# A change to a kernel

A Trainium2 kernel in raw Bass. Each change is traced through the code before it is run; then its result is given, and at the end why.

## The inputs

From the reference program:

~~~python
D_MODEL = 1024
BATCH = 1
SEQ = 512
DEPTH = 1
DEC_BATCH = 1
DEC_SEQ = 32
PAST_LEN = 512
CHUNK = 64
HEAD_DIM = 64
A_HEADS = 8
A_KV = 2
A_GROUP = A_HEADS // A_KV
WINDOW = 128
WIN_CHUNKS = WINDOW // CHUNK
BAND = (WIN_CHUNKS + 1) * CHUNK
B_HEADS = 8
B_KV = 2
B_GROUP = B_HEADS // B_KV
IDX_HEADS = 8
IDX_DIM = 64
TOPK_MAX = 256
Q_BLOCK = 128
N_BUCKETS = 32
MAX_DIST = 128
PLE_DIM = 256
N_GROUPS = 4
EXP_PER_GROUP = 8
N_EXPERTS = N_GROUPS * EXP_PER_GROUP
TOP_K_IN_GROUP = 2
D_EXPERT = 512
MOE_BLOCK = 128
EPS = 1e-6
ATTN_SCALE = HEAD_DIM ** -0.5
IDX_SCALE = IDX_DIM ** -0.5
IDX_HEAD_SCALE = IDX_HEADS ** -0.5
A_Q_W = A_HEADS * HEAD_DIM
A_KV_W = A_KV * HEAD_DIM
B_Q_W = B_HEADS * HEAD_DIM
B_KV_W = B_KV * HEAD_DIM
IDX_Q_W = IDX_HEADS * IDX_DIM
IN_WIDTHS = (A_Q_W, A_KV_W, A_KV_W, B_Q_W, B_KV_W, B_KV_W, IDX_Q_W, IDX_DIM, IDX_HEADS, D_MODEL, D_MODEL)
IN_SPLITS = tuple(int(v) for v in np.cumsum(IN_WIDTHS)[:-1])
IN_W = int(sum(IN_WIDTHS))
~~~

The reference program's inputs, by name, type and shape:

~~~text
x_prompt: float32 [1, 512, 1024]
x_sample: float32 [1, 32, 1024]
cache_win_k: float32 [1, 1, 128, 2, 64]
cache_win_v: float32 [1, 1, 128, 2, 64]
cache_k: float32 [1, 1, 512, 2, 64]
cache_v: float32 [1, 1, 512, 2, 64]
cache_idx_k: float32 [1, 1, 512, 64]
p_prompt: float32 [1, 1, 512, 256]
p_sample: float32 [1, 1, 32, 256]
rel_bias: float32 [32, 16]
g_attn: float32 [1, 1024]
w_in: float32 [1, 1024, 4168]
attn_sink: float32 [1, 8]
w_branch_a: float32 [1, 512, 1024]
w_branch_b: float32 [1, 512, 1024]
w_out: float32 [1, 1024, 1024]
g_ffn: float32 [1, 1024]
w_group: float32 [1, 1024, 4]
b_group: float32 [1, 4]
w_router: float32 [1, 1024, 32]
b_router: float32 [1, 32]
w_up: float32 [1, 32, 1024, 512]
w_gate: float32 [1, 32, 1024, 512]
w_down: float32 [1, 32, 512, 1024]
g_ple: float32 [1, 1024]
w_ple_gate: float32 [1, 1024, 1024]
w_ple: float32 [1, 256, 1024]
g_final: float32 [1024]
~~~

## The kernel

This version passes the check below. Parts that the changes do not touch are left out, as marked.

~~~python
from contextlib import ExitStack
import math
import numpy as np
import concourse.bass as bass
from concourse import mybir
F32 = mybir.dt.float32
BF16 = mybir.dt.bfloat16
F32R = mybir.dt.float32r
I32 = mybir.dt.int32
U32 = mybir.dt.uint32
ALU = mybir.AluOpType
ACT = mybir.ActivationFunctionType
AX = mybir.AxisListType.X
P = 128
D = 1024
KD = D // P
NP = 512
NS = 32
NT = NP + NS
# ... lines 20 to 23 left out
PAST = 512
CHUNK = 64
HD = 64
HEADS = 8
KV = 2
HG = HEADS // KV
WIN = 128
TOPK_P = min(256, NP // 4)
TOPK_S = min(256, (PAST + NS) // 4)
# ... lines 33 to 40 left out
QW = 256
CHUNKS = 2 * D // QW
EPS = 1e-6
BIG = -1e37
OUT = -3.0e38
TAKEN = -3.4e38
# ... lines 47 to 49 left out
OVER = 2 * NT // BLK
# ... lines 51 to 57 left out
assert BODIES * BODY == PAIRS - 1 and 2 * BODY % PLACES == 0
# ... lines 59 to 82 left out
class Use:
    def __init__(self, slot, fill, by, out, before):
        self.slot, self.fill, self.by, self.out, self.before = slot, fill, by, out, before
def ring(uses, slots):
    said, done, order = {}, {}, []
    for n, (name, by) in enumerate(uses):
        done[by] = done.get(by, 0) + 1
        before = (order[n - slots].by, order[n - slots].out) if n >= slots else None
        said[name] = Use(n % slots, n + 1, by, done[by], before)
# ... lines 92 to 94 left out
BLOCKS = [1, 2, 3, 's']
WIDE, WIDE_DONE = ring(
    [(('xT', t), 'dve') for t in range(TILES)] + [(('iq', m), 'act') for m in range(4)]
    + [(('ikT', s), 'dve') for s in 'ps']
    + [(('dots', b, h), 'act') for b in BLOCKS for h in range(HEADS)]
    + [(('kbT', s), 'act') for s in 'ps'] + [(('kaT', s), 'act') for s in 'ps']
# ... lines 101 to 104 left out
UNITS, GROUP_OF, GROUP_UNITS, SET_OF, SET_LAST = [], [], [], [], []
for _br in 'ab':
    for _b in [0, 1, 2, 3, 's']:
        GROUP_UNITS.append([])
        for _j in range(KV if _b == 's' else HEADS):
            GROUP_UNITS[-1].append(len(UNITS))
            GROUP_OF.append(len(GROUP_UNITS) - 1)
            if _j % 4 == 0:
                SET_LAST.append(None)
            SET_OF.append(len(SET_LAST) - 1)
# ... lines 115 to 120 stand in the diff
    return (P if b == 0 else 2 * P) if br == 'a' else P * (b + 1)
LATE, LATE_DONE = ring(
    [((k + g, m), 'act' if k == 'g' else 'dve') for g in 'ab' for m in range(KD) for k in 'gb']
    + [(x, 'dve') for x in [('out', 0), ('out', 1), ('hT', 0), ('out', 2), ('hT', 1), ('out', 3), ('hT', 2),
                            ('out', 4), ('hT', 3), ('lgT', 0), ('hT', 4), ('lgT', 1)]]
    + [('logits', 'dve'), ('ranks', 'dve')], 4)
LAST, LAST_DONE = ring([(('pT', 0), 'act'), (('pT', 1), 'act'), (('pp', 0), 'act'), (('pp', 1), 'act'), (('pp', 2), 'act'),
# ... lines 128 to 133 stand in the diff
        _program(nc, A, ctx)
def _program(nc, A, ctx):
    free_from = [(nc.sbuf_base + 31) // 32 * 32]
    twins = {}
    def twin(v, stage, lo, hi):
        t = nc.alloc_sbuf_tensor_at(name=f"{v.name}_{stage}_{lo}", shape=[P, hi - lo], dtype=F32R,
                                    offset=address[v.name] + 4 * lo)
        twins.setdefault((v.name, stage), []).append((lo, hi, t))
# ... lines 142 to 147 left out
    def rounded(v, stage="merge"):
        at = v.offset - v.offset // v.ap[0][0] * v.ap[0][0]
        for lo, hi, t in twins[(v.tensor.name, stage)]:
            if lo <= at < hi:
                return bass.AP(tensor=t, offset=v.offset // v.ap[0][0] * (hi - lo) + at - lo,
                               ap=[[hi - lo, v.ap[0][1]]] + [list(x) for x in v.ap[1:]])
    def sem(name):
        return ctx.enter_context(nc.semaphore(name))
    x_nat = sb("x_nat", [P, TILES, D])
    hT = sb("hT", [P, KD, PAD])
    xf = sb("xf", [P, TILES, D])
# ... lines 159 to 161 left out
    before = sb("before", [P, P], BF16)
# ... lines 163 to 168 left out
    stat = sb("stat", [P, 4, 10, HEADS])
# ... lines 170 to 173 left out
    assert free_from[0] <= nc.sbuf_usable_end
    for v in (hT, xf):
        for stage in ("merge", "gate"):
            twin(v, stage, 0, 5 * D)
    for lo, hi in ((0, 24), (24, 32.5), (32.5, 56.5), (56.5, 73.5), (80, 97), (97.5, 106), (106.25, 114.25), (115, 139)):
        twin(arena, "merge", int(lo * 256), int(hi * 256))
    for lo, hi in ((0, 16), (16, 24), (24, 32), (32.5, 40.5), (40.5, 48.5), (80, 97.5), (97.5, 115)):
        twin(arena, "front", int(lo * 256), int(hi * 256))
    for lo, hi in ((48, 80), (96, 128), (128, 136)):
        twin(arena, "gate", lo * 256, hi * 256)
    def at(kb, dims, dt=F32):
        n = int(np.prod(dims)) * (2 if dt == BF16 else 4) // 4
        lo = int(kb * 256)
        assert lo + n <= 35700
        v = arena[:, lo:lo + n]
        v = v.bitcast(dt) if dt != F32 else v
        names = "abcd"[:len(dims)]
        if len(dims) == 1:
            return v
        return v.rearrange(f"p ({' '.join(names)}) -> p {' '.join(names)}",
                           **{k: d for k, d in zip(names[1:], dims[1:])})
# ... lines 195 to 201 left out
    kbT = at(64, [NP + PAST + NS])
    ikT = at(68.5, [NP + PAST + NS])
    msk = at(73, [P + 256 + 384 + 512 + PAST + NS], BF16)
# ... lines 205 to 211 stand in the diff
    pr = [at(131 + 2.125 * k, [PAST + NS]) for k in range(3)]
    zero = at(135, [D])
    tab = at(124, [DIST])
    tab2 = at(125.5, [DIST])
    tabp = at(127, [3, DIST], BF16)
    onehot = at(115, [DIST])
    relb = at(117, [16])
# ... lines 219 to 224 stand in the diff
    def q_hi(dst, m, k):
        return dst[:, plane(2 * m + k), 0:512].rearrange("p (c n) -> p c n", c=4)
    kv = x_nat[:, :, :].rearrange("p t n -> p (t n)")
# ... lines 228 to 235 left out
    xff = xf[:, :, :].rearrange("p t n -> p (t n)")
    oT = [xff[:, 0:4 * NT].rearrange("p (h n) -> p h n", h=4), xff[:, 4 * NT:8 * NT].rearrange("p (h n) -> p h n", h=4)]
# ... lines 238 to 241 left out
    hT_hi = at(80, [KD, NT])
    oT_hi = [at(24, [4, NT]), at(97.5, [4, NT])]
    mT = at(56.5, [KD, NT])
    mT_hi = [oT_hi[0][:, m, :] for m in range(4)] + [at(88.25, [4, NT])[:, m, :] for m in range(4)]
    sg = [at(74, [NT]), at(76.25, [NT])]
# ... lines 247 to 256 left out
    rt_gm, rt_km, rt_m1, rt_e21, rt_valid = (rt([TILES, 1]) for _ in range(5))
    rt_el, rt_k8 = rt([TILES, PER]), rt([TILES, PER])
    rt_oh = [rt([TILES, PER]) for _ in range(2)]
    rt_pick = [rt([TILES, EXPERTS]) for _ in range(2)]
    rt_rank, rt_thr, rt_e64, rt_step = rt([PER]), rt([PER]), rt([EXPERTS]), rt([OVER])
    rt_pos, rt_cmp, rt_slot = rt([TILES + 1, EXPERTS]), rt([EXPERTS, PER]), rt([TILES, 2])
    rt_nov, rt_end, rt_d, rt_zero = (rt([EXPERTS]) for _ in range(4))
# ... lines 264 to 267 left out
    assert rt_at[0] <= 139 * 256
# ... lines 269 to 285 left out
    pT = at(80, [2, NT])
    x3n = [at(84.5, [D]), at(88.5, [D])]
    h3_hi = [at(128, [KD, P]), at(132, [KD, P])]
# ... lines 289 to 294 stand in the diff
        return w[lo:hi].rearrange("p (a n) -> p a n", a=2)[:, :, 0:HALF]
    ys = nc.dram_tensor("expert_rows", [SLOTS, D], F32, kind="Internal").ap()
    toep_d = nc.dram_tensor("toeplitz", [3, 16, P, DIST], BF16, kind="Internal").ap()
# ... lines 298 to 305 left out
    f_high, f_split, f_restored, sw_high, sw_split = (sem(n) for n in
        ["f_high", "f_split", "f_restored", "sw_high", "sw_split"])
# ... lines 308 to 313 left out
    tabp_ready = sem("tabp_ready")
    relu_ready, relu_used = sem("relu_ready"), sem("relu_used")
    masks_ready, toep_ready = sem("masks_ready"), sem("toep_ready")
# ... lines 317 to 324 stand in the diff
    m_high, m_split, w_o_high, w_o_split = sem("m_high"), sem("m_split"), sem("w_o_high"), sem("w_o_split")
    w_o_in, p_in, w_pl_in = sem("w_o_in"), sem("p_in"), sem("w_pl_in")
    x_again = sem("x_again")
# ... lines 328 to 352 left out
    def _(sp):
# ... lines 354 to 358 left out
        for n, g in enumerate(['g_attn', 'g_ffn', 'g_ple']):
# ... lines 360 to 368 left out
        for by, count in NORMS[-2:]:
            sp.wait_ge(xn_ready[by], count)
# ... lines 371 to 385 left out
        for hh in range(HG):
            for r in range(3):
                load(toep_s[32 * hh:32 * hh + NS, r],
                     bass.AP(tensor=toep_d.tensor, offset=toep_d[0].offset + (16 * r + hh) * P * DIST + P,
                             ap=[[DIST - 1, NS], [HG * P * DIST, 4], [1, WIN + NS]]), toep_in)
        def load_chunk(q):
            k, col = q % 2, q % 4 * QW
            load(c_gate[k], w_in[:, :, (C_GA, C_GB)[q // 4] + col:(C_GA, C_GB)[q // 4] + col + QW], chunk_in[k])
            for g in range(KV):
                load(c_br[k][g * HD:(g + 1) * HD], A[('w_branch_a', 'w_branch_b')[q // 4]][0].rearrange(
                    "(g h d) n -> g d h n", g=KV, h=HG)[g][:, :, col:col + QW], chunk_in[k])
        sp.wait_ge(wide_full, WIDE[('qa', 3)].fill)
        load_chunk(0)
        sp.wait_ge(ot_out, len(GROUP_UNITS))
# ... lines 400 to 455 left out
    def _(pool):
        n = [0]
        def link(ins):
            n[0] += 1
            ins.then_inc(pool_step, 1)
            pool.wait_ge(pool_step, n[0])
        link(pool.memset(ident[:, :], 0.0))
        link(pool.affine_select(out=ident[:, :], in_=ident[:, :], compare_op=ALU.not_equal, fill=1.0, base=0,
                                pattern=[[-1, P]], channel_multiplier=1))
        link(pool.memset(onesb[:, :], 1.0))
        link(pool.tensor_copy(identb[:, :], ident[:, :]))
        link(pool.affine_select(out=before[:, :], in_=onesb[:, :], compare_op=ALU.is_gt, fill=0.0, base=0,
                                pattern=[[1, P]], channel_multiplier=-1))
# ... lines 469 to 486 left out
        for c in range(KD):
            pool.wait_ge(f_high, c + 1)
            low(hT[:, c, 0:NT], hT_f[:, c, :]).then_inc(f_split, 1)
        for part, (v, br) in enumerate(((slab_kvb, 'b'), (slab_kva, 'a'))):
            pool.wait_ge(sw_high, part + 1)
            low(v, kv_hi[br], "front").then_inc(sw_split, 1)
        def query_weights_low(first, s, dst):
            for m in range(4):
                pool.wait_ge(sw_high, first + m)
# ... lines 496 to 508 left out
        for q, dst in (('qb', qb), ('qa', qx)):
            for m in range(4):
                pool.wait_ge(wide_full, WIDE[(q, m)].fill)
                for h in (2 * m, 2 * m + 1):
                    lo = (1 - h // HG) * HD
                    link(pool.memset(dst[lo:lo + HD, plane(h), :], 0.0))
        pool.sem_inc(q_clean, 1)
        for c in range(KD):
            pool.tensor_tensor(hT[:, c, 0:NT], rounded(hT[:, c, 0:NT]).bitcast(F32), rounded(hT_f[:, c, :]).bitcast(F32),
                               ALU.add).then_inc(f_restored, 1)
        for c in range(KD):
            pool.wait_ge(h_high, c + 1)
            low(hT[:, c, 0:NT], hT_hi[:, c, :]).then_inc(h_split, 1)
# ... lines 522 to 540 left out
    def _(pe):
# ... lines 542 to 558 left out
        for t in range(TILES):
# ... lines 560 to 562 left out
            for c in range(KD):
                mm = pe.transpose(w[:, c, 0:r], xf[0:r, t, c:D:KD], ident[0:r, 0:r])
# ... lines 565 to 567 left out
        pe.matmul(ps[0:16, 6, 0:DIST], relb[0:BUCKETS, :], onehot[0:BUCKETS, :], start=True, stop=True)\
# ... lines 569 to 575 left out
        for t in range(TILES):
            slot = open_slot(NARROW, ('ikw', t), narrow_out)
            by_token(ps[:, 6 + slot, :], slab_ikw, IKW, t).then_inc(narrow_full, 1)
# ... lines 579 to 587 left out
        pe.transpose(w[:, PAST:PAST + NS], ik_n[0:NS, 4, :], ident[0:NS, 0:NS]).then_inc(wide_full, 1)
        pe.wait_ge(wide_out['act'], WIDE[('iq', 3)].out)
        pe.wait_ge(wide_out['dve'], WIDE[('ikT', 's')].out)
        for b in BLOCKS:
            for h in range(HEADS):
                w = wide(open_slot(WIDE, ('dots', b, h), wide_out))
                if b == 's':
                    pe.matmul(w[0:NS, 0:PAST], qx[:, h, NP:NT], ikT[:, NP:NP + PAST], start=True, stop=True)
                    mm = pe.matmul(w[0:NS, PAST:PAST + NS], qx[:, h, NP:NT], ikT[:, NP + PAST:NP + PAST + NS],
# ... lines 597 to 601 left out
        for br, s, c_k, kv_n in (('b', slab_kvb, cb_k, kv_b), ('a', slab_kva, None, kv_a)):
            pe.wait_ge(sw_split, 'ba'.index(br) + 1)
            for t in range(TILES):
                slot = open_slot(NARROW, ('kv' + br, t), narrow_out)
                for c in range(KD):
                    for k, (st, mv) in enumerate(((hT_f, kv_hi[br]), (hT_f, s), (hT, kv_hi[br]))):
                        mm = pe.matmul(ps[0:ROWS[t], 6 + slot, 0:256], rounded(st[:, c, tok(t)]),
# ... lines 609 to 616 left out
            past = PAST if br == 'b' else WIN
# ... lines 618 to 620 left out
        for n, (q, s, dst) in enumerate((('qb', slab[0], qb), ('qa', slab[1], qx))):
            for m in range(4):
                w = wide(open_slot(WIDE, (q, m), wide_out))
                pe.wait_ge(sw_split, 3 + 4 * n + m)
                for c in range(KD):
                    hi, lo = q_hi(dst, m, c // 4)[:, c % 4, :], s[:, c, m * P:(m + 1) * P]
                    for k, (st, mv) in enumerate(((hi, hT_f), (hi, hT), (lo, hT_f))):
# ... lines 628 to 631 left out
                mm.then_inc(wide_full, 1)
        for by in ('dve', 'act'):
            pe.wait_ge(wide_out[by], WIDE_DONE[by])
# ... lines 635 to 648 stand in the diff
                hi = min(n, lo + 512)
                if b == 's':
                    for hh in range(HG):
                        pe.matmul(w[32 * hh:32 * hh + NS, lo:hi], q[:, 2 * hh + j, NP:NT], kT[:, NP + lo:NP + hi],
                                  start=True, stop=False)
                else:
                    k0 = P * (b + 1) - n
                    pe.matmul(w[:, lo:hi], q[:, j, tok(b)], kT[:, k0 + lo:k0 + hi], start=True, stop=False)
            wb = WIN + NS if b == 's' else min(n, TW)
            for r in range(3):
                if b == 's':
                    tp = toep_s[:, r, 2 * (br == 'b') + j, :]
                else:
                    hd = HEADS * (br == 'b') + (j % 2) * HG + j // 2
                    tp = toep[:, r, hd, TW - wb:TW]
                cuts = sorted({n - wb, n} | {c for c in (512,) if n - wb < c < n})
                for lo, hi in zip(cuts, cuts[1:]):
                    mm = pe.matmul(w[:, lo:hi], identb[:, :], tp[:, lo - (n - wb):hi - (n - wb)], start=False,
                                   stop=br == 'a' and r == 2)
            if br == 'b':
                m0, _ = MSK[b]
                for lo in range(0, n, 512):
# ... lines 671 to 685 stand in the diff
                m = min(P, n - k * P)
                mm = pe.transpose(w[0:m, off + k * P:off + (k + 1) * P], pr[u % 3][:, k * P:k * P + m], ident[:, :])
            mm.then_inc(pt_full, 1)
# ... lines 689 to 695 stand in the diff
            tiles = (n + P - 1) // P
            for k in range(tiles):
                m = min(P, n - k * P)
                for h in range(KV):
                    if b != 's':
                        v, rhs = kv_n[:, b + 1 - tiles + k, P:2 * P], pT_sb[k2][:, h, k].rearrange("p a n -> p (a n)")
                        cols = slice(j // 4 * 2 * P, (j // 4 + 1) * 2 * P)
                    else:
                        v, rhs = (c_v[k] if m == P else kv_n[0:m, 4, P:2 * P]), pT_s[k2][0:m, h, k]
                        cols = slice(0, P)
# ... lines 706 to 715 stand in the diff
                weigh(u - 3)
        def three(w, hi, lo, cols, x_hi, x_lo, planes):
            for c in range(planes):
                for k, (st, mv) in enumerate(((hi, x_hi), (hi, x_lo), (lo, x_hi))):
# ... lines 720 to 724 left out
        pe.wait_ge(ot_out, len(GROUP_UNITS))
# ... lines 726 to 741 left out
        def out_rows(t):
            w = wide(open_slot(LATE, ('out', t), late_out))
            for q in range(4):
                if t == 0:
                    pe.wait_ge(w_o_split, q + 1)
                for m in range(KD):
                    if t == 0 and q == 0:
                        pe.wait_ge(m_split, m + 1)
                    for k, (st, mv) in enumerate(((mT_hi[m], w_o_hi[q]), (mT_hi[m], w_o[q]), (mT[:, m, :], w_o_hi[q]))):
# ... lines 751 to 764 left out
        def logits_turned(part, lo, hi):
            w = wide(open_slot(LATE, ('lgT', part), late_out))
            pe.wait_ge(late_out['dve'], LATE[('hT', hi // P - 1)].out)
            for c in range(KD):
                mm = pe.matmul(w[0:GROUPS + EXPERTS, 0:hi - lo], w_rt[:, c, :], hT[:, c, lo:hi], start=c == 0,
                               stop=c == KD - 1)
            mm.then_inc(late_full, 1)
        def turn_rows(t):
# ... lines 773 to 775 left out
            for c in range(KD):
                mm = pe.transpose(w[:, c, 0:r], xf[0:r, t, c:D:KD], ident[0:r, 0:r])
# ... lines 778 to 802 left out
        for by in ('dve', 'act'):
            pe.wait_ge(late_out[by], LATE_DONE[by])
# ... lines 805 to 918 left out
    def _(act):
# ... lines 920 to 936 left out
        for t in (0, 1, 2, 4):
            act.wait_ge(x_in[t], 16)
            r = ROWS[t]
            act.activation(xf[0:r, t, :], x_nat[0:r, t, :], ACT.Square, accum_out=nrm[0:r, t:t + 1]).then_inc(squares, 1)
        act.wait_ge(rstd_ready, 1)
        for t in (0, 2, 4):
            r = ROWS[t]
            act.activation(xf[0:r, t, :], x_nat[0:r, t, :], ACT.Copy, scale=nrm[0:r, t:t + 1]).then_inc(xn_ready['act'], 1)
        def high(dst, src, stage="merge"):
            return act.activation(rounded(dst, stage), src, ACT.Copy)
        act.wait_ge(wide_out['dve'], WIDE[('xT', 4)].out)
        for c in range(KD):
            high(hT_f[:, c, :], hT[:, c, 0:NT]).then_inc(f_high, 1)
        act.wait_ge(q_zeroed, 1)
        def halves(dst, w, m, scale):
            act.activation(by_half(dst[0:HD, 2 * m, :]), banks(w, 0, HD), ACT.Copy, scale=scale)
            return act.activation(by_half(dst[HD:P, 2 * m + 1, :]), banks(w, HD, P), ACT.Copy, scale=scale)
# ... lines 954 to 963 left out
        for b in BLOCKS:
            for h in range(HEADS):
# ... lines 966 to 968 left out
                rows, keys = (NS, PAST + NS) if b == 's' else (P, P * (b + 1))
                act.activation(rl[0:rows, n % 3, 0:keys], w[0:rows, 0:keys], ACT.Relu).then_inc(wide_out['act'], 1)
# ... lines 971 to 977 left out
        for br, dst, past in (('b', kbT, PAST), ('a', kaT, WIN)):
            kv_n = kv_b if br == 'b' else kv_a
            for t in range(TILES):
                slot = NARROW[('kv' + br, t)].slot
                act.wait_ge(narrow_full, NARROW[('kv' + br, t)].fill)
                act.activation(kv_n[0:ROWS[t], t, :], ps[0:ROWS[t], 6 + slot, 0:256], ACT.Copy)\
                    .then_inc(narrow_out['act'], 1)
            w = wide(close(WIDE, ('k' + br + 'T', 'p'), wide_full))
            act.activation(dst[:, 0:NP], w[:, 0:NP], ACT.Copy).then_inc(wide_out['act'], 1)
            w = wide(close(WIDE, ('k' + br + 'T', 's'), wide_full))
            act.activation(dst[:, NP:NP + past + NS], w[:, 0:past + NS], ACT.Copy).then_inc(wide_out['act'], 1)
        act.wait_ge(slab_in['qa'], 16)
        query_weights_high(slab[1], qx)
        for q, dst in (('qb', qb), ('qa', qx)):
            for m in range(4):
                w = wide(close(WIDE, (q, m), wide_full))
                for s in range(2):
                    h = 2 * m + s
                    g = h // HG
# ... lines 997 to 1002 stand in the diff
            g, keys = GROUP_OF[u], unit_keys(br, b)
# ... lines 1004 to 1015 stand in the diff
                high(hT_hi[:, k, :], hT[:, k, 0:NT]).then_inc(h_high, 1)
# ... lines 1017 to 1022 stand in the diff
            high(c_gate_hi[k], c_gate[k]).then_inc(chunk_high, 1)
            high(c_br_hi[k], c_br[k]).then_inc(chunk_high, 1)
# ... lines 1025 to 1030 left out
        def merged_high(m):
            act.wait_ge(late_out['dve'], LATE[('bb', m)].out)
            high(mT_hi[m], mT[:, m, :])
            act.activation(mT_s[:, m, :], mT[:, m, NP:NT], ACT.Copy).then_inc(m_high, 1)
# ... lines 1035 to 1037 left out
        act.wait_ge(ot_out, len(GROUP_UNITS))
# ... lines 1039 to 1061 left out
        for k in range(2):
            act.wait_ge(rt_exp_in, k + 1)
            v = (rt_ge, rt_e21)[k]
            act.activation(v, v, ACT.Exp).then_inc(rt_exp_out, 1)
        def store(s, row, count):
            for g in range(2):
                act.dma_start(ys[row, g * 512:(g + 1) * 512], ye[s][g * BLK:(g + 1) * BLK, :]).then_inc(count, 16)
        def pair(i, j):
            p = i * BODY + j
            for s in range(2):
                act.wait_ge(gu_done, p * 2 + (s + 1))
                act.activation(hid[s], ps[:, 2 + s, 0:256], ACT.Silu).then_inc(sil_done, 1)
            for s in range(2):
                act.wait_ge(dn_done, p * 2 + (s + 1))
                act.wait_ge(ye_stored[s], p * 32 + 32)
                act.activation(ye[s], ps[:, 6 + s, :], ACT.Copy).then_inc(ye_free, 1)
# ... lines 1078 to 1088 left out
        with act.If(n_over > 0):
            with act.Fori(0, n_over) as k:
                act.wait_ge(ov['gu_done'], k + 1)
                act.activation(hid[0], ps[:, 2, 0:256], ACT.Silu).then_inc(ov['sil_done'], 1)
                act.wait_ge(ov['dn_done'], k + 1)
                act.wait_ge(ye_stored[0], 32 + 32 * PAIRS)
                act.activation(ye[0], ps[:, 6, :], ACT.Copy).then_inc(ov['ye_ready'], 1)
# ... lines 1096 to 1098 left out
        for half, (lo, cols) in enumerate(((0, NP), (NP, NS))):
            w = wide(close(LAST, ('pT', half), last_full)).rearrange("p (c t) -> p c t", c=2)
            act.activation(pT[:, :, lo:lo + cols], w[:, :, 0:cols], ACT.Copy).then_inc(last_out['act'], 1)
        def project_p(t):
            w = wide(close(LAST, ('pp', t), last_full))
            if t < TILES - 1:
                ins = act.activation(xf[:, t, :], w, ACT.Copy)
            else:
                for q in range(4):
                    ins = act.activation(xf[0:NS, t, q * QW:(q + 1) * QW], w[32 * q:32 * q + NS, 0:QW], ACT.Copy)
            ins.then_inc(last_out['act'], 1)
# ... lines 1110 to 1139 left out
        for t in range(TILES):
# ... lines 1141 to 1146 left out
            if t < TILES - 1:
                ins = act.activation(sgl[t], w, ACT.Sigmoid)
            else:
                for q in range(4):
                    ins = act.activation(sgl[t][0:NS, q * QW:(q + 1) * QW], w[32 * q:32 * q + NS, 0:QW], ACT.Sigmoid)
            ins.then_inc(last_out['act'], 1)
# ... lines 1153 to 1159 left out
    def _(dve):
        n = [0]
        def link(ins):
            n[0] += 1
            ins.then_inc(dve_step, 1)
            dve.wait_ge(dve_step, n[0])
# ... lines 1166 to 1169 left out
        def rstd(r, col, done=None, n=1):
            v, y, z = nrm[0:r, col:col + n], nrm[0:r, 32:32 + n], nrm[0:r, 38:38 + n]
            link(dve.tensor_scalar(v, v, 1.0 / D, EPS, ALU.mult, ALU.add))
            link(dve.tensor_scalar(y.bitcast(I32), v.bitcast(I32), 1, None, ALU.arith_shift_right))
            link(dve.tensor_scalar(y.bitcast(I32), y.bitcast(I32), -1.0, float(0x5f3759df), ALU.mult, ALU.add))
            for k in range(3):
                if n == 1:
                    link(dve.scalar_tensor_tensor(z, y, y, v, ALU.mult, ALU.mult))
                else:
                    link(dve.tensor_tensor(z, y, y, ALU.mult))
                    link(dve.tensor_tensor(z, z, v, ALU.mult))
                link(dve.tensor_scalar(z, z, -0.5, 1.5, ALU.mult, ALU.add))
                ins = dve.tensor_tensor(y if k < 2 else v, y, z, ALU.mult)
                if k == 2 and done is not None:
                    ins.then_inc(done, 1)
                else:
                    link(ins)
            return v
        def turned(w, r, t, g):
            return dve.tensor_tensor(hT[:, :, t * P:t * P + r], w.rearrange("p (c t) -> p c t", c=KD)[:, :, 0:r],
                                     gains[:, g, :].unsqueeze(2).to_broadcast([P, KD, r]), ALU.mult)
        dve.memset(nrm[:, 4:5], 1.0).then_inc(nrm_set, 1)
        dve.wait_ge(x_in[3], 16)
        link(dve.tensor_tensor_reduce(xf[:, 3, :], x_nat[:, 3, :], x_nat[:, 3, :], 1.0, 0.0, ALU.mult, ALU.add,
# ... lines 1194 to 1197 left out
        for t in (1, 3):
            dve.tensor_scalar(xf[:, t, :], x_nat[:, t, :], nrm[:, t:t + 1], None, ALU.mult).then_inc(xn_ready['dve'], 1)
# ... lines 1200 to 1204 left out
        dve.tensor_copy(tab[0:16, :], ps[0:16, 6, 0:DIST]).then_inc(narrow_out['dve'], 1)
        dve.wait_ge(narrow_out['dve'], NARROW['table'].out)
        link(dve.tensor_tensor(nrm[0:16, 31:32], tab[0:16, 0:1], nrm[0:16, 30:31], ALU.mult))
        link(dve.tensor_scalar(tab[0:16, :], tab[0:16, :], nrm[0:16, 31:32], None, ALU.subtract))
        for r in range(3):
            ins = dve.tensor_copy(tabp[0:16, r, :], tab[0:16, :])
            if r == 2:
                ins.then_inc(tabp_ready, 1)
                break
            link(ins)
            link(dve.tensor_copy(tab2[0:16, :], tabp[0:16, r, :]))
            link(dve.tensor_tensor(tab[0:16, :], tab[0:16, :], tab2[0:16, :], ALU.subtract))
        dve.memset(msk, 0.0)
        for t in range(TILES):
            r = ROWS[t]
            slot = close(NARROW, ('ikw', t), narrow_full)
            src = ps[0:r, 6 + slot, :]
            dve.tensor_copy(ik_n[0:r, t, :].rearrange("p (a n) -> p a n", a=2),
                            src[:, 0:HD].unsqueeze(1).to_broadcast([r, 2, HD]))
            dve.tensor_scalar(iw_n[0:r, t, :], src[:, HD:IKW], IW_SCALE, None, ALU.mult).then_inc(narrow_out['dve'], 1)
        w = wide(close(WIDE, ('ikT', 'p'), wide_full))
        dve.tensor_copy(ikT[:, 0:NP], w[:, 0:NP]).then_inc(wide_out['dve'], 1)
        w = wide(close(WIDE, ('ikT', 's'), wide_full))
# ... lines 1228 to 1236 stand in the diff
                if h == 0:
                    dve.tensor_scalar(sc, a, wt, None, ALU.mult).then_inc(relu_used, 1)
                else:
                    dve.scalar_tensor_tensor(sc, a, wt, sc, ALU.mult, ALU.add).then_inc(relu_used, 1)
# ... lines 1241 to 1247 stand in the diff
            dve.tensor_copy(sinks[32 * hh:32 * hh + NS, HEADS:HEADS + KV], sink_in[32 * hh:32 * hh + NS, hh:HEADS:HG])
        link(dve.memset(nsinks, 0.0))
        link(dve.tensor_scalar(nsinks, sinks, -1.0, None, ALU.mult))
# ... lines 1251 to 1270 stand in the diff
        def row_max(u):
# ... lines 1272 to 1278 stand in the diff
            if br == 'a':
                c, nm = HEADS + j if b == 's' else j, stat[:, 0, GROUP_OF[u], j:j + 1]
                dve.wait_ge(rowmax_step, u + 1)
                dve.tensor_tensor(nm, nm, nsinks[:, c:c + 1], ALU.min).then_inc(max_ready, 1)
        def copy_turned(u):
            br, b, j = UNITS[u]
            keys = unit_keys(br, b)
            dve.wait_ge(pt_full, u + 1)
            w = ps[:, 4:6, :].rearrange("p b n -> p (b n)")
            off = 0 if keys > 512 else 512 * (u % 2)
            full, rest = keys // P * P, keys % P
            if SET_OF[u] >= 2:
                dve.wait_ge(pv_done, SET_OF[u] - 1)
            k2, src = SET_OF[u] % 2, w[:, off:off + full].rearrange("p (k n) -> p k n", n=P)
            if b != 's':
                ins = dve.tensor_copy(pT_sb[k2][:, j % 2, 0:full // P, j // 2 % 2, :], src)
# ... lines 1295 to 1301 stand in the diff
            if br == 'a':
                dve.wait_ge(sink_done, u + 1)
                dve.tensor_tensor(tot, tot, snk, ALU.add).then_inc(sum_step, 1)
        def invert(u):
            br, b, j = UNITS[u]
            tot, inv = (stat[:, q, GROUP_OF[u], j:j + 1] for q in (1, 3))
            if br == 'a':
                dve.wait_ge(sum_step, u + 1)
            else:
                dve.wait_ge(exp_done, u + 1)
            dve.reciprocal(inv, tot).then_inc(inv_step, 1)
        def normalise(u):
            br, b, j = UNITS[u]
            v = pr[u % 3][:, 0:unit_keys(br, b)]
            dve.wait_ge(inv_step, u + 1)
            dve.tensor_scalar(v, v, stat[:, 3, GROUP_OF[u], j:j + 1], None, ALU.mult).then_inc(p_ready, 1)
# ... lines 1318 to 1323 stand in the diff
                    .then_inc(ot_out, 1)
# ... lines 1325 to 1331 stand in the diff
            if 1 <= u <= len(UNITS):
                sum_with_sink(u - 1)
            if u + 1 < len(UNITS):
                row_max(u + 1)
            if 1 <= u <= len(UNITS):
                invert(u - 1)
            if u + 1 < len(UNITS):
# ... lines 1339 to 1346 stand in the diff
            return dve.tensor_tensor(rounded(v, stage), v, rounded(hi, stage).bitcast(F32), ALU.subtract)
        def chunk_lows(q):
            k = q % 2
            for part, (v, hi) in enumerate(((c_gate[k], c_gate_hi[k]), (c_br[k], c_br_hi[k]))):
                dve.wait_ge(chunk_high, 2 * q + part + 1)
                low(v, hi).then_inc(chunk_split, 1)
        def merge(q, j):
# ... lines 1354 to 1357 left out
            if br == 'a':
                dve.tensor_tensor(by_half(mT[:, m, :]), by_half(v), banks(w), ALU.mult).then_inc(late_out['dve'], 1)
            else:
                link(dve.tensor_tensor(by_half(v), by_half(v), banks(w), ALU.mult))
# ... lines 1362 to 1388 left out
        def residual(t):
# ... lines 1390 to 1393 left out
            else:
                for q in range(4):
                    ins = dve.tensor_copy(xf[0:NS, t, q * QW:(q + 1) * QW], w[32 * q:32 * q + NS, 0:QW])
                link(ins)
                dve.tensor_tensor(x_nat[0:NS, t, :], x_nat[0:NS, t, :], xf[0:NS, t, :], ALU.add)\
                    .then_inc(late_out['dve'], 1)
            dve.wait_ge(late_out['dve'], LATE[('out', t)].out)
            link(dve.tensor_tensor_reduce(xf[0:r, t, :], x_nat[0:r, t, :], x_nat[0:r, t, :], 1.0, 0.0, ALU.mult, ALU.add,
                                          nrm[0:r, 5 + t:6 + t]))
            v = rstd(r, 5 + t)
            dve.tensor_scalar(xf[0:r, t, :], x_nat[0:r, t, :], v, None, ALU.mult).then_inc(xf_ready, 1)
        residual(0)
        for t in range(TILES):
            if t + 1 == TILES - 1:
                link(dve.memset(xf[:, TILES - 1, :], 0.0))
# ... lines 1409 to 1422 left out
        for k in range(OVER):
            ins = dve.memset(rt_step[:, k:k + 1], float(k))
# ... lines 1425 to 1460 left out
        dve.tensor_tensor(picks, tmp3, bc(rt_valid, EXPERTS), ALU.mult).then_inc(picks_ready, 1)
# ... lines 1462 to 1472 left out
        count, pos = rt_pos[:, TILES, :], rt_pos[:, 0:TILES, :]
# ... lines 1474 to 1493 left out
        def pick_twice(n, step):
            for t in range(TILES):
                ins = dve.tensor_scalar(pick[:, t, 0:n], iota[:, 0:n], slot_f[:, t, 0:1], None, ALU.is_equal)
            if step is None:
                link(ins)
            else:
                ins.then_inc(pick_step, 1)
                dve.wait_ge(pick_step, step)
            for t in range(TILES):
                ins = dve.scalar_tensor_tensor(pick[:, t, 0:n], iota[:, 0:n], slot_f[:, t, 1:2], pick[:, t, 0:n],
# ... lines 1504 to 1561 left out
        def add_experts(t):
# ... lines 1563 to 1566 left out
            dve.scalar_tensor_tensor(x, yg[0:r, t, 1, :], wts[0:r, t, 1:2], x, ALU.mult, ALU.add).then_inc(x3_ready, 1)
# ... lines 1568 to 1626 left out
~~~

## The check

Each version is built for the chip and then run in the instruction-level simulator with its race detector on. The run must end, and the outputs must be finite and agree with the reference within bounds. A version can fail by a data race, a semaphore race, a deadlock, NaN or inf, wrong values, a read of memory that it has not written, or a refusal by the build. The simulator fills memory that was never written with NaN and refuses most reads of bytes that still belong to an earlier tile.

## Change 1, to the kernel above

~~~diff
--- before.py
+++ after.py
@@ -115,6 +115,13 @@
             SET_LAST[-1] = len(UNITS)
             UNITS.append((_br, _b, _j))
 UNITS_A = len(UNITS) // 2
+SELECT_FROM = UNITS_A + 8
+assert SELECT_FROM + TOPK_S // 8 + 3 < GROUP_UNITS[-1][0]
+AHEAD = 3
+LAG = 2
+COPIES = ['act' if _b != 's' else 'dve' for _br, _b, _j in UNITS]
+def copied(u, by):
+    return COPIES[:u + 1].count(by)
 def unit_keys(br, b):
     if b == 's':
         return WIN + NS if br == 'a' else PAST + NS
@@ -128,6 +135,14 @@
                         (('h3T', 0), 'dve'), (('pp', 3), 'act'), (('pp', 4), 'act'), (('h3T', 1), 'dve')]
                        + [x for t in range(TILES) for x in [(('gate', t), 'act')]
                           + ([(('h3T', t + 2), 'dve')] if t + 2 < TILES else [])], 4)
+def score_banks(u):
+    first = u % 4
+    if unit_keys(*UNITS[u][:2]) <= 512:
+        return [first]
+    first = first // 2 * 2 if u % 2 == 0 else (first + 1) % 4
+    return [first, first + 1]
+def banks_before(u):
+    return max((v for v in range(u) if set(score_banks(v)) & set(score_banks(u))), default=None)
 def program(nc, A):
     ctx = ExitStack()
     with ctx:
@@ -205,7 +220,7 @@
     MSK = {0: (0, P), 1: (P, 256), 2: (P + 256, 384), 3: (P + 640, 512), 's': (P + 1152, PAST + NS)}
     qx = at(80, [HEADS, NT])
     qb = at(97.5, [HEADS, NT])
-    score = at(115, [4, PAST + NS])
+    score = at(115, [3, PAST + NS])
     rl = at(124, [3, PAST + NS])
     pT_sb = [at(115 + 8 * k, [KV, 4, 2, P]) for k in range(2)]
     pT_s = [at(115 + 8 * k, [KV, 5, P]) for k in range(2)]
@@ -219,6 +234,11 @@
     sinks = at(139, [HEADS + 2])
     nsinks = at(139.1, [HEADS + 2])
     hT_f = xf[:, :, :].rearrange("p t n -> p (t n)")[:, 0:KD * NT].rearrange("p (c n) -> p c n", c=KD)
+    score_s = xf[:, :, :].rearrange("p t n -> p (t n)")[:, KD * NT:KD * NT + PAST + NS]
+    def block_score(b):
+        if b == 's':
+            return NS, PAST + NS, score_s[0:NS, :]
+        return P, P * (b + 1), score[:, BLOCKS.index(b), 0:P * (b + 1)]
     kv_hi = {'b': at(32.5, [KD, 256]), 'a': at(40.5, [KD, 256])}
     def plane(h):
         return 2 * (h % HG) + h // HG
@@ -289,6 +309,9 @@
     ps = ctx.enter_context(nc.psum_tensor("ps", [P, 8, 512], F32))
     def wide(slot):
         return ps[:, 2 * slot:2 * slot + 2, :].rearrange("p b n -> p (b n)")
+    def scores_at(u):
+        first = score_banks(u)[0]
+        return ps[:, first:first + 2, :].rearrange("p b n -> p (b n)") if first < 3 else ps[:, 3, :]
     def by_half(v):
         return v.rearrange("p (a n) -> p a n", a=2)
     def banks(w, lo=0, hi=P):
@@ -317,8 +340,8 @@
     kv_stored = sem("kv_stored")
     s_full, max_ready, exp_done, sink_done = sem("s_full"), sem("max_ready"), sem("exp_done"), sem("sink_done")
     rowmax_step, sum_step, inv_step = sem("rowmax_step"), sem("sum_step"), sem("inv_step")
-    p_ready, pt_full, pt_out, pv_done, ot_out = (sem(n) for n in
-        ["p_ready", "pt_full", "pt_out", "pv_done", "ot_out"])
+    p_ready, pt_full, pv_done, ot_out = (sem(n) for n in ["p_ready", "pt_full", "pv_done", "ot_out"])
+    pt_out = {by: sem("pt_out_" + by) for by in ('dve', 'act')}
     chunk_in = [sem("chunk_in0"), sem("chunk_in1")]
     h_high, h_split, o_high, o_split = sem("h_high"), sem("h_split"), sem("o_high"), sem("o_split")
     chunk_high, chunk_split = sem("chunk_high"), sem("chunk_split")
@@ -635,14 +658,14 @@
             pe.wait_ge(narrow_out[by], NARROW_DONE[by])
         def scores(u):
             br, b, j = UNITS[u]
-            if u >= 2:
-                pe.wait_ge(exp_done, u - 1)
+            if banks_before(u) is not None:
+                pe.wait_ge(exp_done, banks_before(u) + 1)
             if u == 0:
                 pe.wait_ge(toep_ready, 1)
                 pe.wait_ge(q_clean, 1)
             if br == 'b' and j == 0:
                 pe.wait_ge(masks_ready, [0, 1, 2, 3, 's'].index(b) + 1)
-            w = wide(u % 2)
+            w = scores_at(u)
             n = unit_keys(br, b)
             q, kT = (qx, kaT) if br == 'a' else (qb, kbT)
             for lo in range(0, n, 512):
@@ -671,15 +694,19 @@
                     hi = min(n, lo + 512)
                     mm = pe.matmul(w[:, lo:hi], identb[:, :], msk[:, m0 + lo:m0 + hi], start=False, stop=True)
             mm.then_inc(s_full, 1)
+        def wait_copied(u):
+            for by in ('dve', 'act'):
+                if copied(u, by) > 0:
+                    pe.wait_ge(pt_out[by], copied(u, by))
         def turn(u):
             br, b, j = UNITS[u]
             n = unit_keys(br, b)
             pe.wait_ge(p_ready, u + 1)
             big = n > 512
             if u >= 1 and (big or unit_keys(*UNITS[u - 1][:2]) > 512):
-                pe.wait_ge(pt_out, u)
+                wait_copied(u - 1)
             elif u >= 2:
-                pe.wait_ge(pt_out, u - 1)
+                wait_copied(u - 2)
             w = ps[:, 4:6, :].rearrange("p b n -> p (b n)")
             off = 0 if big else 512 * (u % 2)
             for k in range((n + P - 1) // P):
@@ -689,7 +716,7 @@
         def weigh(u):
             br, b, j = UNITS[u]
             g, n, k2 = GROUP_OF[u], unit_keys(br, b), SET_OF[u] % 2
-            pe.wait_ge(pt_out, u + 1)
+            wait_copied(u)
             if j < 4 and g >= 2:
                 pe.wait_ge(ot_out, g - 1)
             kv_n, c_v = (kv_a, [ca_v]) if br == 'a' else (kv_b, [cb_v[:, k, :] for k in range(4)])
@@ -706,10 +733,11 @@
                     mm = pe.matmul(ps[h * HD:(h + 1) * HD, 6 + g % 2, cols], v[:, h * HD:(h + 1) * HD], rhs,
                                    start=k == 0, stop=k == tiles - 1)
             mm.then_inc(pv_done, 1)
-        scores(0)
+        for u in range(AHEAD):
+            scores(u)
         for u in range(len(UNITS) + 3):
-            if u + 1 < len(UNITS):
-                scores(u + 1)
+            if u + AHEAD < len(UNITS):
+                scores(u + AHEAD)
             if 2 <= u < len(UNITS) + 2:
                 turn(u - 2)
             if u >= 3 and u - 3 == SET_LAST[SET_OF[u - 3]]:
@@ -997,6 +1025,15 @@
                     ins = act.activation(by_half(dst[g * HD:(g + 1) * HD, plane(h), :]), banks(w, s * HD, (s + 1) * HD),
                                          ACT.Copy, scale=HD ** -0.5)
                 ins.then_inc(wide_out['act'], 1)
+        def copy_turned(u):
+            br, b, j = UNITS[u]
+            k2, tiles = SET_OF[u] % 2, unit_keys(br, b) // P
+            act.wait_ge(pt_full, u + 1)
+            if SET_OF[u] >= 2:
+                act.wait_ge(pv_done, SET_OF[u] - 1)
+            act.activation(pT_sb[k2][:, j % 2, 0:tiles, j // 2 % 2, :],
+                           ps[:, 4 + u % 2, 0:tiles * P].rearrange("p (k n) -> p k n", n=P), ACT.Copy)\
+                .then_inc(pt_out['act'], 1)
         act.wait_ge(consts_in, 16 * CONSTS)
         act.wait_ge(rows_zeroed, 16 * ZEROINGS)
         for u, (br, b, j) in enumerate(UNITS):
@@ -1004,12 +1041,14 @@
             act.wait_ge(max_ready, u + 1)
             if u >= 3:
                 act.wait_ge(pt_full, u - 2)
-            act.activation(pr[u % 3][:, 0:keys], wide(u % 2)[:, 0:keys], ACT.Exp, bias=stat[:, 0, g, j:j + 1],
+            act.activation(pr[u % 3][:, 0:keys], scores_at(u)[:, 0:keys], ACT.Exp, bias=stat[:, 0, g, j:j + 1],
                            accum_out=stat[:, 1, g, j:j + 1]).then_inc(exp_done, 1)
             if br == 'a':
                 c = HEADS + j if b == 's' else j
                 act.activation(stat[:, 2, g, j:j + 1], sinks[:, c:c + 1], ACT.Exp,
                                bias=stat[:, 0, g, j:j + 1]).then_inc(sink_done, 1)
+            if u >= LAG and COPIES[u - LAG] == 'act':
+                copy_turned(u - LAG)
             k, odd = divmod(u - UNITS_A, 2)
             if odd == 1 and 0 <= k < KD:
                 act.wait_ge(f_restored, KD)
@@ -1017,6 +1056,9 @@
             if odd == 1 and KD <= k < KD + 4:
                 act.wait_ge(ot_out, len(GROUP_UNITS) // 2)
                 high(oT_hi[0][:, k - KD, :], oT[0][:, k - KD, :]).then_inc(o_high, 1)
+        for u in range(len(UNITS) - LAG, len(UNITS)):
+            if COPIES[u] == 'act':
+                copy_turned(u)
         def chunk_highs(q):
             k = q % 2
             act.wait_ge(chunk_in[k], 48 * (q // 2 + 1))
@@ -1228,9 +1270,9 @@
         dve.tensor_copy(ikT[:, NP:NP + PAST + NS], w[:, 0:PAST + NS]).then_inc(wide_out['dve'], 1)
         dve.wait_ge(narrow_out['dve'], NARROW_DONE['dve'])
         k = 0
-        for s, b in enumerate(BLOCKS):
-            rows, keys, t = (NS, PAST + NS, 4) if b == 's' else (P, P * (b + 1), b)
-            sc = score[0:rows, s, 0:keys]
+        for b in BLOCKS:
+            rows, keys, sc = block_score(b)
+            t = 4 if b == 's' else b
             for h in range(HEADS):
                 dve.wait_ge(wide_out['act'], WIDE[('dots', b, h)].out)
                 a, wt = rl[0:rows, k % 3, 0:keys], iw_n[0:rows, t, h:h + 1]
@@ -1241,7 +1283,7 @@
                 k += 1
                 dve.wait_ge(relu_used, k)
             if b != 's':
-                link(dve.memset(score[0:CHUNK, s, keys - CHUNK:keys], OUT))
+                link(dve.memset(sc[0:CHUNK, keys - CHUNK:keys], OUT))
         dve.tensor_copy(sinks[:, 0:HEADS].rearrange("p (h g) -> p h g", g=KV),
                         sink_in[:, :].rearrange("p (g h) -> p h g", g=KV))
         for hh in range(HG):
@@ -1251,20 +1293,23 @@
         link(dve.memset(msk[0:CHUNK, CHUNK:P], BIG))
         dve.sem_inc(masks_ready, 1)
         top = nrm[:, 16:24]
-        for s, b in enumerate(BLOCKS):
-            rows, keys = (NS, PAST + NS) if b == 's' else (P, P * (b + 1))
-            sc = score[0:rows, s, 0:keys]
-            for it in range((TOPK_S if b == 's' else TOPK_P) // 8):
-                link(dve.max(top[0:rows], sc))
-                link(dve.match_replace(sc, top[0:rows], sc, TAKEN))
+        def next_eight(b):
+            rows, _, sc = block_score(b)
+            link(dve.max(top[0:rows], sc))
+        def take_eight(b):
+            rows, _, sc = block_score(b)
+            link(dve.match_replace(sc, top[0:rows], sc, TAKEN))
+        def mask(b):
+            rows, keys, sc = block_score(b)
             m0, _ = MSK[b]
-            if b != 's':
-                dve.tensor_scalar(msk[:, m0:m0 + keys], sc, TAKEN, BIG, ALU.not_equal, ALU.mult).then_inc(masks_ready, 1)
-            else:
-                for hh in range(HG):
-                    ins = dve.tensor_scalar(msk[32 * hh:32 * hh + NS, m0:m0 + keys], sc, TAKEN, BIG, ALU.not_equal,
-                                            ALU.mult)
-                ins.then_inc(masks_ready, 1)
+            for lo in range(0, P, 32) if b == 's' else (0,):
+                ins = dve.tensor_scalar(msk[lo:lo + rows, m0:m0 + keys], sc, TAKEN, BIG, ALU.not_equal, ALU.mult)
+            ins.then_inc(masks_ready, 1)
+        for b in BLOCKS[:-1]:
+            for _ in range(TOPK_P // 8):
+                next_eight(b)
+                take_eight(b)
+            mask(b)
         dve.wait_ge(toep_in, 16 * 13)
         dve.memset(toep[0:CHUNK, 0, 0:HEADS, TW - CHUNK:TW], BIG)
         dve.memset(toep[CHUNK:P, 0, 0:HEADS, 0:CHUNK], BIG).then_inc(toep_ready, 1)
@@ -1272,7 +1317,7 @@
             br, b, j = UNITS[u]
             g, keys = GROUP_OF[u], unit_keys(br, b)
             dve.wait_ge(s_full, u + 1)
-            ins = dve.tensor_reduce(stat[:, 0, g, j:j + 1], wide(u % 2)[:, 0:keys], AX, ALU.max, negate=True)
+            ins = dve.tensor_reduce(stat[:, 0, g, j:j + 1], scores_at(u)[:, 0:keys], AX, ALU.max, negate=True)
             ins.then_inc(rowmax_step if br == 'a' else max_ready, 1)
         def max_with_sink(u):
             br, b, j = UNITS[u]
@@ -1295,7 +1340,7 @@
             else:
                 dve.tensor_copy(pT_s[k2][:, j, 0:full // P, :], src)
                 ins = dve.tensor_copy(pT_s[k2][0:rest, j, full // P, :], w[0:rest, off + full:off + full + P])
-            ins.then_inc(pt_out, 1)
+            ins.then_inc(pt_out['dve'], 1)
         def sum_with_sink(u):
             br, b, j = UNITS[u]
             tot, snk = (stat[:, q, GROUP_OF[u], j:j + 1] for q in (1, 2))
@@ -1318,6 +1363,8 @@
         def copy_outputs(g):
             br, b, _ = UNITS[GROUP_UNITS[g][0]]
             o = oT[br == 'b']
+            if g == 0:
+                dve.wait_ge(f_restored, KD)
             dve.wait_ge(pv_done, SET_OF[GROUP_UNITS[g][-1]] + 1)
             if b == 's':
                 dve.tensor_copy(o[:, :, NP:NT], ps[:, 6 + g % 2, 0:P].rearrange("p (h n) -> p h n", h=HG))\
@@ -1325,7 +1372,6 @@
             else:
                 dve.tensor_copy(o[:, :, tok(b)], ps[:, 6 + g % 2, :].rearrange("p (h n) -> p h n", h=HG))\
                     .then_inc(ot_out, 1)
-        dve.wait_ge(f_restored, KD)
         row_max(0)
         max_with_sink(0)
         for u in range(len(UNITS) + 4):
@@ -1339,8 +1385,13 @@
                 max_with_sink(u + 1)
             if 1 <= u <= len(UNITS):
                 normalise(u - 1)
-            if 2 <= u < len(UNITS) + 2:
+            if 2 <= u < len(UNITS) + 2 and COPIES[u - 2] == 'dve':
                 copy_turned(u - 2)
+            if 0 <= u - SELECT_FROM < TOPK_S // 8:
+                next_eight('s')
+                take_eight('s')
+            if u - SELECT_FROM == TOPK_S // 8:
+                mask('s')
             if u >= 4 and u - 4 == GROUP_UNITS[GROUP_OF[u - 4]][-1]:
                 copy_outputs(GROUP_OF[u - 4])
         def low(v, hi, stage="merge"):
~~~

### Trace

1. The hunks in order:
   - Constants: `SELECT_FROM`, `AHEAD`, `LAG`, `COPIES`, `copied`.
   - `score_banks` and `banks_before`: score units now rotate over single PSUM banks 0-3.
   - `score` shrinks to 3 rows. `score_s` is placed in the tail of `xf`. `scores_at` is new.
   - `pt_out` becomes two semaphores, one per engine.
   - PE: the waits in `scores`, `turn` and `weigh` change, and scores run 3 ahead.
   - ACT: a new `copy_turned`, a new source for Exp, and a tail loop.
   - DVE: block scores and selection are restructured, the 's' selection moves into the unit loop, and the `f_restored` wait moves into `copy_outputs`.

2. Constants. Each branch has 4*8+2 = 34 units, so `UNITS_A` is 34, there are 68 units, and `SELECT_FROM` is 42. `TOPK_S` = min(256, 544//4) = 136, which gives 17 rounds. The assert is 42+17+3 = 62 < 66 and holds. Selection runs at DVE trips 42..58, and `mask('s')` runs at trip 59.

3. Score banks. Only branch b block 's' has 544 keys, in units 66 and 67. Unit 66 has first 2, is even, and takes [2, 3]. Unit 67 has first 3, is odd, and takes [0, 1]. Every other unit has at most 512 keys and one bank, u%4. For bank 3, `scores_at` gives `ps[:, 3, :]`, exactly 512 columns. Nothing leaves its banks.

4. Are banks reused too early? `banks_before(4)` = 0, so the wait is `exp_done` 1. `banks_before(40)` = 36, so the wait is 37. `banks_before(66)` = 63, so the wait is 64; unit 62 is earlier and covered. `banks_before(67)` = 65, so the wait is 66. Exp(u) itself waits `max_ready`, which follows the DVE reduce of the same bank, so both readers are finished. The first three units start after the PE waits for `WIDE_DONE` and `NARROW_DONE`. The collision rule of the Trainium skill's PSUM page (two engines, same bank and quadrant) is respected here.

5. Transpose banks 4 and 5. A small `turn(u)` writes bank 4+u%2 after `wait_copied(u - 2)`, which covers both engines' counts. ACT reads `ps[:, 4 + u % 2, 0:tiles * P]`, at most 512 columns. At the change of copier, unit 32 (DVE, bank 4) waits for ACT's copy of 30, and unit 34 (ACT, bank 4) waits for DVE's copy of 32. Big unit 66 waits for 65, and 67 waits for 66. Counts: `copied(33,'act')` = 32 and `copied(33,'dve')` = 2; each semaphore has one incrementing engine in order. No wait can be met by the wrong increment.

6. `pT_sb` writes by ACT. The destination slice matches the old DVE one, and non-'s' keys are multiples of 128, so no remainder is dropped. For set s >= 2 the wait is `pv_done` >= s-1, that is, set s-2 weighed. Set 8 is written by DVE with `pv_done` 7, after set 6. Set 10 is written by ACT with `pv_done` 9, after set 8. `weigh` waits for all copies up to its last unit.

7. Could ACT's first write at 115 KiB hit DVE still reading `score` or `rl`? `copy_turned(0)` waits `pt_full` 1, from `turn(0)`, which waits `p_ready` 1. DVE issues that after the selections of blocks 1-3 and after all `rl` reads. The Trainium skill calls the VectorE queue strict FIFO, and the last linked selection was waited on. `mask(3)` is followed by further linked and waited work before normalise(0). `onehot` and `relb` were read by PE matmuls earlier. `tabp` was handed over through `toep_in`, then `toep_ready`. Ordered.

8. `score_s` occupies xf floats 4352..4896 of 5120. `hT_f` ends at 4352, and so does `oT[1]` (8*544). Earlier content of rows 0:32 was tile 4 of the normalised x, transposed by PE before ('xT', 4) was copied out by DVE, so overwriting follows. Head 0 writes all 544 columns with `tensor_scalar` before heads 1..7 accumulate. `residual` and the memset of xf tile 4 come much later, on DVE itself. The region stays intact until trip 59.

9. Selection in the loop: each `max` and `match_replace` is linked, and `top` is nrm 16:24, while the unit loop uses `stat`. `mask('s')` writes rows 0:32, 32:64, 64:96 and 96:128 of msk columns 1280..1824; the score reads start at quadrant 0. These are the same four writes as before. `masks_ready` goes 1 (block 0), 2, 3, 4, then 5. PE needs 5 in `scores(66)` at PE trip 63. Reaching DVE trip 59 needs row_max(60) and work for units up to 58, with outputs through group 7 at most: all issued before PE trip 63. No cycle.

10. The moved `f_restored` wait. Pool adds read `hT_f` and write hT. The only DVE writes over `hT_f` in the unit loop are in `copy_outputs`; group 0 comes first and waits for `KD`. Pool's other work, the q memsets, is ordered to PE by `q_clean`. ACT's hT reads keep their own wait. PE's reads of `hT_f` precede the scores on its queue, and the group output follows `pv_done`. This closes too.

11. ACT's own order: Exp(u), then copy(u-2). Copy(u-2) needs turn(u-2), at PE trip u after scores(u+3). That waits for exp_done u, that is exp(u-1), already done. turn(u-2) needs `p_ready` u-1 from DVE trip u-1, which needs scores(u) and exp(u-2). It also needs copied(u-4), made after exp(u-2). First trip: ACT u=2 copies 0; PE trip 2 needs exp(1). Last: at ACT u=67 unit 65 is copied; 66 and 67 belong to DVE, so the tail loop issues nothing.

12. Longer waits. `copy_outputs` at trip L+4 waits for weigh(L) at PE trip L+3. That needs scores(L+6), so exp(L+2), fed by DVE trip L+1. It needs copied(L), after exp(L+2). For group 4, L=33: PE trip 36 needs DVE's copy of 33 at trip 35, before trip 37. ACT's waits: `f_restored` at u=35 depends on pool only; at u=51 `ot_out` 5 comes from DVE trip 37. No cycle forms.

13. hT_hi over `qx`, now that PE runs ahead: ACT writes it from u=35, after exp(33) saw `s_full` 34, so all branch-a score reads are complete.

14. The riskiest new access is ACT's write of `pT_sb` over old score memory, closed by `act.wait_ge(pt_full, u + 1)` and `pv_done`. The next is `score_s` living past the first attention outputs, closed by the 4352 boundary. Some allocations and DMAs are left out, which leaves a small doubt. No fault was found; a pass is expected.

Verdict before the run: it passes the check (chance of passing: 87 in 100).

### Result

The version deadlocked.

~~~text
DeadlockException: Deadlock detected!
simulate(): machine quiescent with 51 timeline(s) still parked — deadlock:
  core 0 I-142: parked on SemWait { wait: SyncWait { sync_type: semaphore, id: 156, ant_name: Some("ot_out"), wait_mode: sem_ge_imm, wait_value: Some(10), wait_reg: None }, receive_overhead_ns: 0 }
  core 0 I-2285: parked on SemWait { wait: SyncWait { sync_type: semaphore, id: 148, ant_name: Some("exp_done"), wait_mode: sem_ge_imm, wait_value: Some(66), wait_reg: None }, receive_overhead_ns: 29 }
  core 0 I-532: parked on SemWait { wait: SyncWait { sync_type: semaphore, id: 163, ant_name: Some("o_high"), wait_mode: sem_ge_imm, wait_value: Some(5), wait_reg: None }, receive_overhead_ns: 35 }
[cut]
~~~

## Trying a fix

The message parks I-2285 on `exp_done` 66. `scores(67)` asks for that count, because `banks_before(67)` is 65. It is issued at PE trip 64, as `AHEAD` is 3. On ACT, Exp(65) waits for `pt_full` 63, which `turn(62)` increments. PE runs `turn(62)` in the same trip 64, but after `scores(67)`. PE and ACT therefore wait for each other. For single-bank units `scores(u + 3)` needs only Exp(u - 1), and so misses this cycle; the two-bank unit 67 needs Exp(u + 1). The parks on `ot_out` 10 and `o_high` 5 are likely consequences; the list is cut. The line at fault is `scores(u + AHEAD)` standing before `turn(u - 2)`. A repair that keeps the banks and the ACT guard on `pr` must issue `turn(62)` first. Swapping the two calls keeps the lead, the banks and the ACT guard on `pr`.

~~~diff
--- before.py
+++ after.py
@@ -737,8 +737,8 @@
             scores(u)
         for u in range(len(UNITS) + 3):
+            if 2 <= u < len(UNITS) + 2:
+                turn(u - 2)
             if u + AHEAD < len(UNITS):
                 scores(u + AHEAD)
-            if 2 <= u < len(UNITS) + 2:
-                turn(u - 2)
             if u >= 3 and u - 3 == SET_LAST[SET_OF[u - 3]]:
                 weigh(u - 3)
~~~

At trip 64, `turn(62)` needs `p_ready` 63 and the copy of unit 60, both reachable from Exp(62) and scores issued by trip 61. Its increment frees Exp(65), then `scores(67)`. In general `turn(u - 2)` needs DVE trip u-1, whose `row_max(u)` uses scores issued at trip u-3, so the swap closes no new cycle. Banks and counts stay the same. The remaining risk is a fault in the last units or later stages that the deadlock hid. Chance of passing: 90 in 100.

The patched version passed the check.

The run confirms that the swap removes the deadlock and that no second fault was hidden behind it in the simulator; the patched version was not run on a chip. It cures the fault: the PE queue now issues `turn(62)` before `scores(67)`. One detail of the account above the patch needs adding: ACT is held one step sooner, at u = 64, where `copy_turned(62)` waits for the same `pt_full` 63 and stands before Exp(65) on its queue. Exp(65) has that wait too, so the cycle would exist without the copy. `AHEAD = 3` stays. Given up, in every trip, is issuing the scores while `turn(u - 2)` still waits. Swapping only in trip 64 would also mend the printed cycle.

## Why change 1 failed

The rule is that a queue held at a wait never issues the later instruction that would satisfy it. Before the change, scores ran one unit ahead and waited for `exp_done` u - 1, so `scores(67)` came in trip 66, two trips after `turn(62)`. A chip would hang too (not run). The Trainium skill's page on debugging hangs lists an unsatisfiable set of semaphore waits as a cause.

The trace in hindsight. Step 11 went wrong. It states that `scores(u+3)` "waits for exp_done u, that is exp(u-1), already done". That holds for one-bank units, where the previous user is four units back. Step 4 had already worked out the exception, 66 for unit 67, but step 11 never put it in.

Its "last" trip was ACT u=67, which is past the point where the queues stop; PE trip 64 was not traced. Setting `banks_before(67)` = 65 beside `act.wait_ge(pt_full, u - 2)` at u = 65, and placing `turn(62)` in the PE loop, would have shown the cycle in the printed code. The patched version changes only that placing.

Step 12's relation, "scores(L+6), so exp(L+2)", holds for the last units of groups, which it is about, where unit L+6 exists, but no group ends at 61, so it never names `scores(67)`. `weigh(61)`, the end of a set only, also lies behind `scores(67)` in trip 64, so "No cycle forms" did not follow. Step 14's "No fault was found" rests on step 11.

To carry over. When a change issues work further ahead on a queue, put each unit's actual wait value into its trip, above all for units with an irregular footprint (here the two-bank ones at the end). Follow each wait through the other queues, and check that every increment it comes to depend on from the waiting queue itself is issued there before the wait.
